# A change to a kernel

A Trainium2 kernel in raw Bass. Each change is traced through the code before it is run; then its result is given, and at the end why.

## The inputs

From the reference program:

~~~python
D_MODEL = 1024
BATCH = 1
SEQ = 512
DEPTH = 2
GRID_W = 64
CTX_LEN = 256
EPS = 1e-6
ATTN_Q_BLOCK = 128
NA_HEADS = 4
NA_HEAD_DIM = 64
NA_WIN_H = 8
NA_WIN_W = 16
NA_WIDTH = NA_HEADS * NA_HEAD_DIM
MLA_HEADS = 4
MLA_Q_RANK = 256
MLA_KV_RANK = 128
MLA_NOPE_DIM = 64
MLA_ROPE_DIM = 32
MLA_V_DIM = 64
MLA_WIDTH = MLA_HEADS * MLA_V_DIM
ROPE_THETA = 10000.0
GLA_HEADS = 4
GLA_DK = 64
GLA_DV = 128
GLA_KW = GLA_HEADS * GLA_DK
GLA_VW = GLA_HEADS * GLA_DV
GLA_GATE_RANK = 16
GLA_TAU = 16.0
GLA_CHUNK = 64
N_BRANCH = 3
N_EXPERTS = 16
EXPERT_FF = 1024
EC_CAPACITY = 2
IN_SIZES = (NA_WIDTH, NA_WIDTH, NA_WIDTH,
            MLA_Q_RANK, MLA_KV_RANK, MLA_ROPE_DIM,
            GLA_KW, GLA_KW, GLA_VW, GLA_GATE_RANK, GLA_GATE_RANK, GLA_VW,
            D_MODEL, D_MODEL, D_MODEL)
D_IN = sum(IN_SIZES)
kernel_name = 'hybrid_na_mla_gla_ec_diffusion_block'
_drawn_inputs = setup_inputs
def setup_inputs(seed: int = 0) -> dict:
    key = jax.random.key(seed)
    ks = iter(jax.random.split(key, 32))
    def nrm(shape, std):
        return jax.random.normal(next(ks), shape, jnp.float32) * std
    def gain(shape):
        return 1.0 + nrm(shape, 0.02)
    D = D_MODEL
    return {
        'x': nrm((BATCH, SEQ, D), 1.0),
        'c': nrm((BATCH, D), 1.0),
        'ctx': nrm((BATCH, CTX_LEN, D), 1.0),
        'c_ctx': nrm((D,), 1.0),
        'ada_w': nrm((DEPTH, D, 6 * D), 0.5 * D ** -0.5),
        'ada_b': nrm((DEPTH, 6 * D), 0.01),
        'norm1': gain((DEPTH, D)),
        'norm2': gain((DEPTH, D)),
        'w_in': nrm((DEPTH, D, D_IN), D ** -0.5),
        'na_rpb': nrm((DEPTH, NA_HEADS, 2 * NA_WIN_H - 1, 2 * NA_WIN_W - 1), 0.1),
        'mla_q_norm': gain((DEPTH, MLA_Q_RANK)),
        'mla_w_uq': nrm((DEPTH, MLA_Q_RANK, MLA_HEADS * (MLA_NOPE_DIM + MLA_ROPE_DIM)), MLA_Q_RANK ** -0.5),
        'mla_kv_norm': gain((DEPTH, MLA_KV_RANK)),
        'mla_w_ukv': nrm((DEPTH, MLA_KV_RANK, MLA_HEADS * (MLA_NOPE_DIM + MLA_V_DIM)), MLA_KV_RANK ** -0.5),
        'gla_w_af': nrm((DEPTH, GLA_GATE_RANK, GLA_KW), GLA_GATE_RANK ** -0.5),
        'gla_b_af': 1.0 + nrm((DEPTH, GLA_KW), 0.5),
        'gla_w_ab': nrm((DEPTH, GLA_GATE_RANK, GLA_KW), GLA_GATE_RANK ** -0.5),
        'gla_b_ab': 1.0 + nrm((DEPTH, GLA_KW), 0.5),
        'gla_o_norm': gain((DEPTH, GLA_DV)),
        'w_br_a': nrm((DEPTH, NA_WIDTH, D), NA_WIDTH ** -0.5),
        'w_br_b': nrm((DEPTH, MLA_WIDTH, D), MLA_WIDTH ** -0.5),
        'w_br_c': nrm((DEPTH, GLA_VW, D), GLA_VW ** -0.5),
        'w_out': nrm((DEPTH, D, D), D ** -0.5),
        'moe_router': nrm((DEPTH, D, N_EXPERTS), D ** -0.5),
        'moe_w_gate': nrm((DEPTH, N_EXPERTS, D, EXPERT_FF), D ** -0.5),
        'moe_w_up': nrm((DEPTH, N_EXPERTS, D, EXPERT_FF), D ** -0.5),
        'moe_w_down': nrm((DEPTH, N_EXPERTS, EXPERT_FF, D), EXPERT_FF ** -0.5),
        'final_norm': gain((D,)),
    }
def setup_inputs(seed=0):
    import zlib
    import numpy as np
    out = dict(_drawn_inputs(seed))
    spreads = {}
    factors = {'ada_b': 4.844,
     'norm1': 7.158,
     'norm2': 6.112,
     'na_rpb': 8.0,
     'mla_q_norm': 8.0,
     'mla_kv_norm': 8.0,
     'gla_o_norm': 8.0,
     'final_norm': 3.116}
    for name, (base, spread) in spreads.items():
        noise = np.random.default_rng([zlib.crc32(name.encode()), seed]).standard_normal(out[name].shape)
        drawn = base * np.exp(spread * noise) if base else spread * noise
        out[name] = __import__('jax').numpy.asarray(drawn.astype(out[name].dtype))
    for name, factor in factors.items():
        out[name] = (out[name] * factor).astype(out[name].dtype)
    return out
~~~

## The kernel

This version passes the check below. Parts that the changes do not touch are left out, as marked.

~~~python
from contextlib import ExitStack
import numpy as np
import concourse.bass as bass
from concourse import mybir
F32 = mybir.dt.float32
F32R = mybir.dt.float32r
ALU = mybir.AluOpType
ACT = mybir.ActivationFunctionType
AX_X = mybir.AxisListType.X
P = 128
D = 1024
KD = D // P
# ... lines 13 to 23 left out
DQK = DH + ROPE
# ... lines 25 to 29 left out
CAPL, CAPC = 2 * SEQ // E, 2 * CTX // E
GE = 4
ROWS = CAPL + CAPC
# ... lines 33 to 38 left out
def pair_steps():
    out = [("gu", 0, kp) for kp in range(4)]
    for j in range(GE):
        out += [("gu", j + 1, kp) for kp in range(4)] if j + 1 < GE else []
        out += [("down", j, kp) for kp in range(4)]
    return out
PAIR_STEPS = pair_steps()
PAIR_LOADS = [(j, matrix, kp) for what, j, kp in PAIR_STEPS for matrix in (("gate", "up") if what == "gu" else ("down",))]
# ... lines 47 to 49 left out
def pair_used(what, j):
    return PAIR_SLOTS + PAIR_LOADS.index((j, "up" if what == "gu" else "down", 3)) + 1
def pair_turned_after(n):
    what, j, kp = PAIR_STEPS[n]
    return (j - 1 if what == "gu" and kp == 0 and j else j + 1 if (what, j, kp) == ("down", GE - 2, 3) else None)
# ... lines 55 to 70 left out
K_ID, K_TRI, K_IOTA, K_WIN, K_COS, K_SIN, K_ONE, K_ROW = 0, 128, 384, 448, 512, 640, 768, 896
# ... lines 72 to 101 left out
def hybrid_kernel(nc, a, out):
    ctx = ExitStack()
    with ctx:
# ... lines 105 to 159 left out
        ident = cst[:, K_ID:K_ID + P]
# ... lines 161 to 226 left out
        g_hid = carve(ringf, 0, 512)
        g_rows = [carve(ringf, 2, D), carve(ringf, 6, D), carve(ar, 85, D)]
# ... lines 229 to 236 left out
        c_hidT, c_xg, c_act = carve(ar, 64, KD, ROWS), carve(ar, 67, KD, GE, ROWS), carve(ar, 79, 3, 512)
        fin_row = carve(ar, 90, D)
        fin = carve(ar, 4, SEQ // P, D)
        ps = [ctx.enter_context(nc.psum_tensor(f"ps{i}", [P, 512], F32)) for i in range(8)]
# ... lines 241 to 245 left out
        ADA = {"first": 8, "na": 20, "mla": 7, "route": 13}
# ... lines 247 to 321 left out
        MIX_AT = ([("na", u, place) for u in range(24) for place in (0, 1)] + [("lat", t, place) for t in range(NT) for place in (0, 1)]
# ... lines 323 to 421 left out
        gu_silu, hid_ok = sem("gu_silu"), sem("hid_ok")
        hidT_up, hidT_act = sem("hidT_up"), sem("hidT_act")
        ye_ok, sc_up, x_ok = sem("ye_ok"), sem("sc_up"), sem("x_ok")
        fin_ok, stored = sem("fin_ok"), sem("stored")
        dve_own, act_own = sem("dve_own"), sem("act_own")
        turn_own = sem("turn_own")
        lgT_ok = sem("lgT_ok")
        NJ = [sum(len(v) for v in projections(l).values()) for l in range(DEPTH)]
        NSEG = [len(segments(l)) for l in range(DEPTH)]
        NQ = [len(q_tiles(l)) for l in range(DEPTH)]
        UNITS = [H * n for n in NQ]
        NORMS = [n for l in range(DEPTH) for n in (NT, NQ[l])] + [SEQ // P]
        CTX_NORMS = [n for l in range(DEPTH) for n in (1, NSEG[l] - 1)]
        def col(row):
            return vT[:, row:row + 1]
        cosr, sinr = [cst[:, at:at + 128].rearrange("p (t r) -> p t r", r=ROPE) for at in (K_COS, K_SIN)]
        XG_DVE = (3, 5, 7)
        def scaled_by(g, dt):
# ... lines 440 to 448 stand in the diff
            at = 3 + GE * (g % 2) + j
            return row_at[:, at:at + 1]
        def x_back(ti):
            return pair_in[ti], 16 * slot_landings(DEPTH - 1, ti)
        def slot_landings(l, slot):
            loads = sum(len(range(slot, TURNS * PER_TURN, slots)) for slots in SLOTS_OF[:l] if slot < slots)
            return loads + max(1, LATE_SLOTS.count(slot)) + (1 if l and slot < NT else 0)
        def slot_count(l, j, slots):
            return sum(1 for k in range(KD) if k % slots == j % slots) * l + j // slots + 1
        def tile(t):
            return slice(t * P, (t + 1) * P)
        def jobs_done(eng, l, name):
            n = last_job(l, name)
# ... lines 462 to 469 left out
        def before(name, l):
            if name in ATTENTION:
                return sum(ATTENTION[name](i // 2) for i in range(l))
            return sum(COUNTS[name](i) if callable(COUNTS[name]) else COUNTS[name] for i in range(l))
# ... lines 474 to 509 left out
        COUNTS = {
# ... lines 511 to 523 left out
            "lg_up": 2, "gu_silu": 2 * E, "hid_ok": 2 * E, "hidT_up": 2 * E, "hidT_act": 2 * E, "ye_ok": 2 * E, "turn_own": lambda l: (2 + l) * TURNS,
# ... lines 525 to 535 left out
        def _(sp):
# ... lines 537 to 601 left out
            def pair_loads(l, g):
                for i, (j, matrix, kp) in enumerate(PAIR_LOADS):
# ... lines 604 to 616 left out
                    src = a["moe_w_" + matrix][l, bass.ds(g * GE + j, 1), kp * 256:kp * 256 + 256, :]
# ... lines 618 to 661 left out
        def _(pool):
            nc.gpsimd.memset(mst[:, :, :], 1.0)
            nc.gpsimd.memset(router[:, KD, :], 0.0).then_inc(p_used, PAIR_SLOTS)
            def rows_fetched(g):
                if g:
                    pool.wait_ge(xg_up, KD * g)
                for p in range(3):
                    pool.wait_ge(row_at_ok, 4 * g + p + 1)
                    nc.gpsimd.indirect_dma_start(g_rows[p], None, xn2_spill, bass.IndirectOffsetOnAxis(row_at[:, p:p + 1], 0)).then_inc(rows_in, 16)
            def rows_added(g, j):
                pool.wait_ge(ye_ok, g * 8 + 2 * j + 2)
                if g or j:
                    pool.wait_ge(scattered, 16 * (GE * g + j))
                nc.gpsimd.indirect_dma_start(x_acc, bass.IndirectOffsetOnAxis(slot_row(g, j)[0:ROWS, :], 0), ye[j][0:ROWS, :], None,
# ... lines 676 to 684 left out
            for l in range(DEPTH):
# ... lines 686 to 689 left out
                if l:
                    pool.wait_ge(ye_ok, before("ye_ok", l))
# ... lines 692 to 728 left out
        def _(pe):
            mm, tr = nc.tensor.matmul, nc.tensor.transpose
            def modulation_products(events):
                for h, k in events:
                    alone = h >= ada_first("na")
                    if k is None:
                        pe.wait_ge(ada_copied, h + 1)
                        for c in range(2):
                            last = tr(ada_bank(h)[:, 256 + P * c:256 + P * c + ADA_ROWS], ada_row[0:ADA_ROWS, tile(c)], ident[0:ADA_ROWS, 0:ADA_ROWS])
# ... lines 738 to 749 left out
                    last = mm(ada_bank(h)[r:r + 2, 0:256], silc[:, :, k], w[:, k, :],
# ... lines 751 to 753 left out
            def late_product(h):
# ... lines 755 to 758 left out
                for k in range(KD):
                    r = 32 * (k % ADA_COLS)
                    last = mm(to[r:r + 2, :], silc[:, :, k], w[:, k, :], start=k < ADA_COLS, stop=k >= KD - ADA_COLS)
                last.then_inc(ada_up, 1)
            def late_turned(h):
                pe.wait_ge(ada_copied, h + 1)
                pe.wait_ge(ada_raw, h)
                for c in range(2):
                    last = mm(late_sums(h)[1][:, 2 * c:2 * c + 2], ada_row[0:ADA_ROWS, tile(c)], group_sum[0:ADA_ROWS, :], start=True, stop=True)
# ... lines 768 to 785 left out
            def project_step(l, name, i, k, bank):
# ... lines 787 to 795 left out
                for at, (stationary, moving) in enumerate(parts):
                    last = mm(to, stationary, moving, start=at == 0 and k == 0, stop=at == 2 and k == KD - 1)
# ... lines 798 to 805 left out
            def mix_steps(l, stage, u, place):
# ... lines 807 to 813 left out
                for k in range(KD // 2 * half, KD // 2 * (half + 1)):
                    if k == 0:
                        split_there(l, NJ[l] + i)
                        first = i == 0 or MIX_AT[l][2 * i][0] != MIX_AT[l][2 * i - 1][0]
                        if i > (0 if l == 0 or first else 1):
                            pe.wait_ge(mix_copied, before("mix_copied", l) + (i if l == 0 or first else i - 1))
                    for n, (w, h) in enumerate(((w_hi, h_hi), (w_hi, h_lo), (w_lo, h_hi))):
                        last = mm(to, w[:, k, cols], h[:, k, seg], start=n == 0 and k == 0, stop=n == 2 and k == KD - 1)
                    if k == KD - 1:
                        last.then_inc(mix_up, 1)
            def norm_and_first_jobs(l):
                s, done = 2 * l, 2 * KD * l
                def turned(k):
                    if k >= 2:
                        pe.wait_ge(h_hi_ok, done + 2 * (k - 2) + 2)
                        pe.wait_ge(h_raw_ok, done + 2 * (k - 2) + 2)
                    for t in range(CT, NT):
                        last = tr(ps[2 + k % 2][:, tile(t - CT)], xn1[:, t, tile(k)], ident)
                    last.then_inc(hl_up, 1)
                    for t in range(CT):
# ... lines 834 to 840 stand in the diff
                split_there(l, 0)
                if l:
                    kept_running(ps[0], 2)
                for k in range(KD):
                    pe.wait_ge(h_lo_ok, KD * l + k + 1)
                    for n, (name, i) in enumerate((("ga", 0), ("ga", 1), ("gqk", 0), ("gqk", 1))):
                        project_step(l, name, i, k, ps[(0, 1, 6, 7)[n]])
                    if k + 2 < KD:
                        turned(k + 2)
            def kept_running(bank, n):
                for _ in range(n):
                    mm(bank[:, :], ident, cst[:, 0:512], start=True, stop=True)
            def norm_transposes(l):
# ... lines 854 to 857 left out
                else:
                    kept_running(ps[6], 5)
                pe.wait_ge(xn_ok, sum(NORMS[:s + 1]))
                def logits(ks):
                    for k in ks:
                        pe.wait_ge(h_lat, before("h_lat", l) + k + 1)
                        last = mm(ps[0][32 * (k % 4):32 * (k % 4) + 32, :], routers[:, E * k:E * k + 32], hT[:, k, LAT], start=k < 4, stop=k >= 4)
                    if CTX_NORMS[s]:
                        for k in ks:
                            pe.wait_ge(h_ctx, before("h_ctx", l) + k + 1)
                            last = mm(ps[1][32 * (k % 4):32 * (k % 4) + 32, 0:CTX], routers[:, E * k:E * k + 32], hT[:, k, CX],
# ... lines 869 to 871 left out
                for k in range(KD):
                    if k >= 2:
                        pe.wait_ge(h_lat, before("h_lat", l) + k - 1)
                    for t in range(CT, NT):
                        last = tr(ps[2 + k % 2][:, tile(t - CT)], xn2[:, t, tile(k)], ident)
                    last.then_inc(hl_up, 1)
                    if CTX_NORMS[s]:
                        if k >= 2:
                            pe.wait_ge(h_ctx, before("h_ctx", l) + k - 1)
                        for t in range(CT):
                            last = tr(ps[4 + k % 2][:, tile(t)], xn2[:, t, tile(k)], ident)
# ... lines 883 to 886 left out
            def modulation(l):
                pe.wait_ge(cst_in, 16)
                pe.wait_ge(vec_in, before("vec_in", l) + 160)
                if l:
                    pe.wait_ge(ye_ok, before("ye_ok", l))
                tr(ps[1][:, 0:R_ALL], vecs[0:R_ALL, :], ident[0:R_ALL, 0:R_ALL]).then_inc(vecs_up, 1)
                if l == 0:
                    pe.wait_ge(silu_ok, 1)
                    modulation_products(ada_events("first", 0, 1))
                    pe.wait_ge(ada_raw, ADA["first"])
# ... lines 897 to 910 left out
            def decay_logits(l, u):
# ... lines 912 to 915 left out
                for i, seg in enumerate((LAT, CX)):
                    if u:
                        pe.wait_ge(z_dve, before("z_dve", l) + 2 * (u - 1) + i + 1)
                    mm(ps[4 + i][:, 0:seg.stop - seg.start], w_decay[0:2 * RANK, d, tile(kt)], aT[0:2 * RANK, seg],
                       start=True, stop=True).then_inc(z_up, 1)
            def keys_end(l, u):
# ... lines 922 to 924 left out
                for t in range(CT, NT):
                    last = tr(ps[6][:, tile(t - CT)], k_end[u % 2][:, tile(t)], ident)
                last.then_inc(ke_up, 1)
                for t in range(CT):
                    last = tr(ps[7][:, tile(t)], k_end[u % 2][:, tile(t)], ident)
                last.then_inc(ke_up, 1)
            def chunk_states(l):
# ... lines 932 to 934 left out
                for i in range(KV_STEPS):
                    if i >= 2:
                        pe.wait_ge(state_ok, before("state_ok", l) + 2 * (i - 2) + 2)
                    for h in range(H):
                        for d in range(2):
                            c = order(d)[i]
                            t, r = c // 2, C * (c % 2)
                            last = mm(ps[4 + 2 * d + i % 2][64 * (h % 2):64 * (h % 2) + 64, tile(h // 2)],
# ... lines 943 to 952 left out
            def gla_outputs(l):
# ... lines 954 to 956 left out
                def scores(k):
# ... lines 958 to 960 left out
                    for d in range(2):
                        for e in range(2):
                            r = slice(64 * e, 64 * e + 64)
                            last = mm(ps[e][:, tile(d)], kd[r, d, j, tile(t)], qd[r, d, j, tile(t)], start=True, stop=True)
                    last.then_inc(a_up, 2)
                def values(k):
# ... lines 967 to 971 left out
                    for e in range(2):
                        h = 2 * j + e
                        mm(ps[2 + e][:, tile(j)], a_sum[:, e, :], g_v[:, t, h * DV:(h + 1) * DV], start=True, stop=False, skip_group_check=True)
                    for d in range(2):
                        for e, c in ((0, 0), (1, 1), (0, 1), (1, 0)):
                            r = slice(64 * e, 64 * e + 64)
                            last = mm(ps[2 + e][C * c:C * c + C, tile(j)], qd[r, d, j, t * P + C * c:t * P + C * c + C],
                                      states[r, d, 2 * t + c, j, :], start=False, stop=True, skip_group_check=True)
                    last.then_inc(go_up, 2)
                def turn(ti):
# ... lines 982 to 984 left out
                    for h in range(H):
                        last = tr(ps[6 + ti % 2][:, tile(h)], g_o[:, ti % 2, h, :], ident)
# ... lines 987 to 996 left out
            def attention(l, i):
# ... lines 998 to 1001 left out
                def paired_scores(u):
# ... lines 1003 to 1007 left out
                    if t >= CT:
                        for e, (q, kk) in enumerate(operands):
                            mm(ps[2 * e][:, :], q, kk[:, LAT], start=True, stop=True)
                    for e, (q, kk) in enumerate(operands):
                        mm(ps[2 * e + 1][:, 0:CTX], q, kk[:, CX], start=True, stop=True).then_inc(s_up, 1)
                def scores(u):
# ... lines 1014 to 1018 left out
                    q, kk = qT[0:DQK, h, tile(t)], kT[0:DQK, h, :]
                    if u >= 2:
                        pe.wait_ge(s_exp, before("s_exp", idx) + u - 1)
                    if t >= CT:
                        mm(ps[2 * (u % 2)][:, :], q, kk[:, LAT], start=True, stop=True)
                    mm(ps[2 * (u % 2) + 1][:, 0:CTX], q, kk[:, CX], start=True, stop=True).then_inc(s_up, 1)
                def turn_latent(u):
                    pe.wait_ge(s_exp, before("s_exp", idx) + u + 1)
                    if us[u][1] >= CT:
                        if lats[u] >= 2:
                            pe.wait_ge(p_act, before("p_act", idx) + lats[u] - 1)
                        for t in range(CT, NT):
                            last = tr(ps[4][:, tile(t - CT)], prob[:, u % 2, tile(t)], ident)
                        last.then_inc(p_lat, 1)
                def turn_context(u):
# ... lines 1034 to 1037 left out
                    for t in range(CT):
                        last = tr(ps[5][:, tile(t)], prob[:, u % 2, tile(t)], ident)
                    last.then_inc(p_up, 1)
                def values(p):
# ... lines 1042 to 1046 left out
                    for kt in keys:
                        for e in range(2):
                            h = us[2 * p + e][0]
                            v = nav[:, kt, 64 * h:64 * h + 64] if i == 0 else mv[:, kt, h, :]
                            mm(ps[5][64 * e:64 * e + 64, 256:384], v, probT[:, e, kt, :], start=kt == 0, stop=kt == keys[-1])
                    pe.wait_ge(sum_ok, before("sum_ok", idx) + 2 * p + 2)
                    for e in range(2):
                        last = mm(ps[5][64 * e:64 * e + 64, 384:512], ones[:, 0:64], sum_diag[:, e, :], start=True, stop=True)
# ... lines 1055 to 1072 left out
            def latent_heads(l):
                pe.wait_ge(mla_n, before("mla_n", l) + NT)
                n = 0
                for f in range(3):
                    for seg in ((LAT, CX) if f == 2 else segments(l)):
# ... lines 1078 to 1080 left out
                        for t in tiles:
                            last = tr(ps[n % 4][:, tile(t - tiles[0])], dqb[:, t, tile(f)], ident)
# ... lines 1083 to 1086 left out
                def up(t):
                    if t >= 2:
                        pe.wait_ge(qk_tok, before("qk_tok", l) + t - 1)
                    if t in q_tiles(l):
                        for k in range(2):
                            mm(ps[4 + 2 * (t % 2)][:, 0:H * DQK], dqnT[:, k, tile(t)], w_uq[:, k, :], start=k == 0, stop=k == 1)
                    mm(ps[5 + 2 * (t % 2)][:, :], dkvnT[:, tile(t)], w_ukv, start=True, stop=True).then_inc(qk_up, 1)
                def turn(t):
                    pe.wait_ge(qk_tok, before("qk_tok", l) + t + 1)
                    if t in q_tiles(l):
                        if t > q_tiles(l)[0]:
                            pe.wait_ge(qkT_act, before("qkT_act", l) + t - q_tiles(l)[0])
                        for h in range(H):
                            tr(ps[0][0:DQK, tile(h)], q_tok[:, h, :], ident)
                    if t:
                        pe.wait_ge(qkT_dve, before("qkT_dve", l) + t)
                    for h in range(H):
                        last = tr(ps[1][0:DQK, tile(h)], k_tok[:, h, :], ident)
                    last.then_inc(qkT_up, 1)
                up(0)
                for t in range(NT):
                    if t + 1 < NT:
                        up(t + 1)
# ... lines 1110 to 1114 left out
            def merge(l):
                q = 0
                for j in range(KD):
                    for si, seg in enumerate(segments(l)):
                        size = seg.stop - seg.start
                        for b, kts in enumerate(BRANCH_TILES):
# ... lines 1121 to 1124 left out
                            for k in kts:
# ... lines 1126 to 1128 left out
                                for i, (w, x) in enumerate(((hi, oT_hi), (hi, oT_lo), (lo, oT_hi))):
                                    last = mm(ps[2 * (q % 4) + 1][:, 0:size], w, x[:, k, seg], start=i == 0 and k == kts[0],
# ... lines 1131 to 1135 left out
                for half in range(2):
                    hi, lo = out_hi_at[half], out_low(half)
                    for t in q_tiles(l):
                        if q >= 4:
                            pe.wait_ge(y_ok, before("y_ok", l) + q - 3)
                        for n, k in enumerate(range(KD) if half else OUT_K):
# ... lines 1142 to 1145 left out
                            for i, (y, w) in enumerate(((y_hi, hi), (yT_lo, hi), (y_hi, lo))):
                                last = mm(ps[2 + q % 4][:, :], y[:, k, tile(t)], w[:, k, :], start=i == 0 and n == 0,
# ... lines 1148 to 1157 left out
            def gate_row_product(l, n):
# ... lines 1159 to 1161 left out
                mm(ps[n % 2][:, :], ones, diag.rearrange("p a b -> p (a b)"), start=True, stop=True).then_inc(grow_up, 1)
            def route(l):
# ... lines 1164 to 1166 left out
                for t in q_tiles(l):
                    bank, at = (ps[2], t - CT) if t >= CT else (ps[3], t)
                    last = tr(bank[:, LG_ROWS * at:LG_ROWS * at + LG_ROWS], lgT[0:LG_ROWS, tile(t)], ident[0:LG_ROWS, 0:LG_ROWS])
# ... lines 1170 to 1174 left out
                for t in q_tiles(l):
                    bank, r, at = (ps[1], 0, t - CT) if t >= CT else (ps[2], 0, t)
                    last = tr(bank[r:r + E, tile(at)], aff[:, t, :], ident)
                last.then_inc(affT_up, 1)
                if l == 0:
# ... lines 1180 to 1183 left out
                    kept_running(ps[5], 3)
                    pe.wait_ge(ada_raw, 48)
                else:
                    kept_running(ps[6], 15)
                pe.wait_ge(top_ok, before("top_ok", l) + 1)
                for t in q_tiles(l):
                    r, at = (0, t - CT) if t >= CT else (32, t)
                    last = tr(ps[3 if t >= CT else 4][:, t * E:(t + 1) * E], slotT[r:r + E, tile(at)], ident[r:r + E, r:r + E])
                last.then_inc(slot_up, 1)
            def pair_arrived(l, g, i):
                n = g * PER_TURN + i
                slot = n % SLOTS_OF[l]
                pe.wait_ge(pair_in[slot], 16 * (slot_landings(l, slot) + n // SLOTS_OF[l] + 1))
            def experts_in_groups(l):
                GATHER_AT = ((0, 1), (2, 3), (4, 5), (6, 7))
                def gate_up(g, j, first, final):
                    for kp in range(4):
                        i = PAIR_LOADS.index((j, "gate", kp))
                        pair_arrived(l, g, i)
                        pair_arrived(l, g, i + 1)
                        gate, up = raw_pair(l, g, i), raw_pair(l, g, i + 1)
# ... lines 1205 to 1217 stand in the diff
                def down(g, j, gathers=False):
                    for dt in GATHER_AT[0] if gathers else ():
                        gather(g + 1, dt)
                    pe.wait_ge(hidT_act, before("hidT_act", l) + g * 8 + (2 * j + 2))
                    if 0 < j < GE - 1:
                        pe.wait_ge(ye_ok, before("ye_ok", l) + g * 8 + 2 * j)
                    first_half, second_half, rest = down_banks(j)
                    for kp in range(4):
                        i = PAIR_LOADS.index((j, "down", kp))
                        for dt in GATHER_AT[kp] if gathers and kp else ():
                            gather(g + 1, dt)
                        pair_arrived(l, g, i)
                        for kk in range(2):
                            k = 2 * kp + kk
                            w, flags = raw_pair(l, g, i)[:, kk, :], dict(start=k == 0, stop=k == KD - 1)
                            rows = [c_hidT[:, k, 32 * b:32 * b + 32] for b in range(3)]
                            for b in range(3):
                                mm(first_half[32 * b:32 * b + 32, :], rows[b], w[:, 0:512], **flags)
                            mm(second_half[96:128, 0:256], rows[0], w[:, 768:1024], **flags)
                            mm(first_half[96:128, 0:256], rows[1], w[:, 768:1024], **flags)
                            for b in range(3):
                                mm(second_half[32 * b:32 * b + 32, 0:256], rows[b], w[:, 512:768], **flags)
                            last = mm(rest[96:128, 0:256], rows[2], w[:, 768:1024], **flags)
                        last.then_inc(p_used, 1)
                def hidden_turned(g, j):
                    pe.wait_ge(hid_ok, before("hid_ok", l) + g * 8 + (2 * j + 2))
                    if g and j == 0:
                        pe.wait_ge(ye_ok, before("ye_ok", l) + g * 8)
                    for b, rows in enumerate((c_act[0:ROWS, 0, :], g_hid[0:ROWS, :])):
                        for k in range(4):
                            last = tr(ps[4 + b][:, k * ROWS:(k + 1) * ROWS], rows[:, tile(k)], ident[0:ROWS, 0:ROWS])
                        last.then_inc(hidT_up, 1)
                def slots_found(g, ps_of=range(3)):
                    pe.wait_ge(sel_ok, before("sel_ok", l) + g + 1)
                    for p in ps_of:
                        t0, n = (CT, 4) if p < 2 else (0, CT)
                        for t in range(n):
                            pick = g_sel[0][:, t, 2 * p:2 * p + 2, :] if p < 2 else g_sel[1][:, t, :, :]
                            last = mm(ps[slot_bank(g, p)][:, 384 + 5 * p:389 + 5 * p], pick.rearrange("p a b -> p (a b)").bitcast(F32), turn_w[:, t0 + t, :],
                                      start=t == 0, stop=t == n - 1)
                        last.then_inc(slots_up, 1)
                def gather(g, dt):
                    if dt == 0:
                        pe.wait_ge(rows_in, 48 * g + 48)
# ... lines 1262 to 1276 stand in the diff
                        if j == 2 and not final:
                            pe.wait_ge(weights_ok, g + 2)
                            pe.wait_ge(row_at_ok, 4 * g + 8)
                        hidden_turned(g, j)
                    down(g, GE - 1, gathers=not final)
                slots_found(0)
                kept_running(ps[3], 6)
                for dt in range(KD):
                    gather(0, dt)
                pe.wait_ge(weights_ok, 1)
                pe.wait_ge(row_at_ok, 4)
                turn(0, True, False)
                for g in range(1, TURNS - 1):
                    turn(g, False, False)
                turn(TURNS - 1, False, True)
                kept_running(ps[0], 7)
            def experts_paired(l):
                nq = 2 * NQ[l]
                gelu_banks = [[ps[0], ps[1]], [ps[2], ps[3]]]
                def gate_up(g, n):
                    _, j, kp = PAIR_STEPS[n]
                    i = PAIR_LOADS.index((j, "gate", kp))
                    if kp == 0 and j >= 2:
                        pe.wait_ge(hid_ok, before("hid_ok", l) + g * 8 + (2 * (j - 2) + 2))
                    pair_arrived(l, g, i)
                    pair_arrived(l, g, i + 1)
                    for kk in range(2):
                        k = 2 * kp + kk
                        if kk and pair_turned_after(n) is not None:
                            hidden_there(g, pair_turned_after(n))
                        for half in range(2):
                            bank = gelu_banks[j % 2][half]
                            for c in range(2):
                                last = mm(bank[64 * c:64 * c + 64, :], p_xg[:, k, j, :],
                                          raw_pair(l, g, i + c)[:, kk, 512 * half:512 * half + 512],
                                          start=k == 0, stop=k == KD - 1)
                    last.then_inc(p_used, 2)
                def down(g, n):
                    _, j, kp = PAIR_STEPS[n]
                    i = PAIR_LOADS.index((j, "down", kp))
                    if kp == 0:
                        pe.wait_ge(hidT_act, before("hidT_act", l) + g * GE + (j + 1))
                        if j:
                            pe.wait_ge(ye_ok, before("ye_ok", l) + g * 8 + 2 * j)
                    pair_arrived(l, g, i)
                    for kk in range(2):
                        k = 2 * kp + kk
                        if kk and pair_turned_after(n) is not None:
                            hidden_there(g, pair_turned_after(n))
                        for half in range(2):
                            last = mm(ps[5][64 * half:64 * half + 64, :], p_hidT[:, k, :],
                                      raw_pair(l, g, i)[:, kk, 512 * half:512 * half + 512], start=k == 0, stop=k == KD - 1)
                    last.then_inc(p_used, 1)
                def hidden_there(g, j):
                    pe.wait_ge(hid_ok, before("hid_ok", l) + g * 8 + (2 * j + 2))
                    if j:
                        pe.wait_ge(hidT_act, before("hidT_act", l) + g * GE + j)
                def hidden_turned(j):
                    for k in range(KD):
                        last = tr(ps[4][:, k * CAPL:(k + 1) * CAPL], hid[0:CAPL, tile(k)], ident[0:CAPL, 0:CAPL])
                    last.then_inc(hidT_up, 1)
                def gather(g, dt, ahead=False):
# ... lines 1339 to 1343 left out
                    for t in range(4):
                        last = mm(bank[:, 0:GE * CAPL], xn2[:, CT + t, tile(dt)],
                                  sel_l[:, t, :, :].rearrange("p a b -> p (a b)"), start=t == 0, stop=t == 3)
                    last.then_inc(xg_up, 1)
                def selection_turned(g, first):
                    pe.wait_ge(sel_ok, before("sel_ok", l) + g + 1)
                    if not first:
                        pe.wait_ge(x_ok, before("x_ok", l) + g * nq)
                    for p in range(2):
                        for t in range(4):
                            last = tr(ps[6 + p][:, tile(t)], selw_l[:, t, 2 * p:2 * p + 2, :].rearrange("p a b -> p (a b)"), ident)
                        last.then_inc(selT_up, 1)
                def scatter(g, q):
                    if q == 0:
                        pe.wait_ge(ye_ok, before("ye_ok", l) + g * 8 + 8)
# ... lines 1359 to 1362 left out
                    for p in range(2):
                        last = mm(ps[6 + q % 2][:, :], selT_l[:, p, tile(t - CT)], ye_l[:, p, cols], start=p == 0, stop=p == 1)
                    last.then_inc(sc_up, 1)
                def last_scatter(p, q):
                    m = p * nq + q
                    if q == 0:
                        pe.wait_ge(ye_ok, before("ye_ok", l) + (TURNS - 1) * 8 + 4 * p + 4)
# ... lines 1370 to 1373 left out
                    mm(ps[6 + q % 2][:, :], selT_l[:, p, tile(t - CT)], ye_l[:, p, cols], start=True, stop=True).then_inc(sc_up, 1)
                def turn(g, first, final):
                    if not first:
                        pe.wait_ge(xg_sum_ok, before("xg_sum_ok", l) + g * KD + KD)
                    for n, (what, j, kp) in enumerate(PAIR_STEPS):
                        if first and n < 4:
# ... lines 1380 to 1383 left out
                        if pair_turned_after(n) is not None:
                            hidden_turned(pair_turned_after(n))
                        if not first and n < nq:
                            scatter(g - 1, n)
                        if n == PAIR_SEL:
                            selection_turned(g, first)
                        if final and PAIR_EARLY <= n < PAIR_EARLY + nq:
                            last_scatter(0, n - PAIR_EARLY)
                        if not final and n >= PAIR_GATHER:
                            if n == PAIR_GATHER:
                                pe.wait_ge(hid_ok, before("hid_ok", l) + g * 8 + 8)
# ... lines 1395 to 1421 left out
        def _(act):
# ... lines 1423 to 1474 left out
            def modulated_high(l):
                for k in range(KD):
                    for i, (up, seg, bank) in enumerate(((hl_up, LAT, ps[2 + k % 2]), (hc_up, CX, ps[4 + k % 2]))):
                        act.wait_ge(up, KD * 2 * l + k + 1 if i == 0 else KD * sum(CTX_NORMS[:2 * l]) + k + 1)
# ... lines 1479 to 1529 left out
                    act.wait_ge(p_lat, before("p_lat", idx) + sum(t >= CT for _, t in us[:u + 1]))
                    if u >= 2:
                        act.wait_ge(o_up, before("o_up", idx) + u // 2)
                    do(probT[:, u % 2, CT:NT, :].rearrange("p a b -> p (a b)"), ps[4][:, :], ACT.Copy).then_inc(p_act, 1)
                for u in range(n + 1):
                    if u < n:
                        exps(u)
                    if u >= 1:
                        copy(u - 1)
                    mix_split(l, ("na", "mla")[i], u)
                    if i == 0:
                        latents_squared(l, u)
            def grouped(l):
                def silu(g, j):
# ... lines 1544 to 1552 stand in the diff
                        act.wait_ge(p_used, before("p_used", l) + g * PER_TURN + pair_used("down", j - 1))
                    for b in range(2):
                        act.wait_ge(hidT_up, before("hidT_up", l) + g * 8 + (2 * j + b + 1))
                        do(c_hidT[:, 4 * b:4 * b + 4, :], ps[4 + b][:, 0:4 * ROWS].rearrange("p (a b) -> p a b", a=4), ACT.Copy
                           ).then_inc(hidT_act, 1)
                def gathered(g, dt):
# ... lines 1559 to 1565 stand in the diff
                    act.wait_ge(row_at_ok, 4 * g + 4)
                    if g >= 2:
                        act.wait_ge(ye_ok, before("ye_ok", l) + (g - 1) * 8)
                    for j in range(GE):
                        w, at = slot_w[:, g % 2, j, :], 384 + 5 * (j // 2) + j
                        lat, ctx_rows = ps[slot_bank(g, j // 2)][:, at:at + 1], ps[slot_bank(g, 2)][:, 394 + j:395 + j]
                        r, c = 64 * (j % 2), 32 * j
                        do(w[0:64, 0:1], lat[r:r + 64, :], ACT.Copy)
                        do(w[64:96, 0:1], ctx_rows[c:c + 32, :], ACT.Copy)
                        do(w[96:128, 0:1], lat[r:r + 32, :], ACT.Copy)
                        do(w[96:128, 1:2], lat[r + 32:r + 64, :], ACT.Copy)
                        last = do(w[96:128, 2:3], ctx_rows[c:c + 32, :], ACT.Copy)
                    last.then_inc(weights_ok, 1)
                def turn(g, final):
# ... lines 1580 to 1594 left out
            def paired(l):
                def silu(g, j):
                    act.wait_ge(p_used, before("p_used", l) + g * PER_TURN + pair_used("gu", j))
                    for half in range(2):
                        if j:
                            act.wait_ge(hid_ok, before("hid_ok", l) + g * 8 + (2 * (j - 1) + half + 1))
                        do(g_act[64:128, half, :], ps[2 * (j % 2) + half][0:64, :], ACT.Silu).then_inc(gu_silu, 1)
# ... lines 1602 to 1615 left out
                def turn(g, final):
                    for n, (what, j, kp) in enumerate(PAIR_STEPS):
                        if what == "gu" and kp == 3:
# ... lines 1619 to 1631 left out
            for l in range(DEPTH):
                if l == 0:
                    act.wait_ge(vecs_ok, 1)
                    do(silc[:, :, :], vT[:, R_C:R_C + 16].rearrange("p (a b) -> p a b", a=2), ACT.Silu).then_inc(silu_ok, 1)
# ... lines 1636 to 1690 left out
                for ti, t in enumerate(q_tiles(l)):
                    do(g_og[:, t, :], g_og[:, t, :], ACT.Silu).then_inc(og_silu, 1)
# ... lines 1693 to 1812 left out
        def _(dve):
# ... lines 1814 to 1934 left out
            def attention(l, i):
# ... lines 1936 to 1961 left out
                def inverted(u):
# ... lines 1963 to 1969 left out
                    v.tensor_scalar(sum_diag[:, u % 2, :], ident, st[:, c + 6:c + 7], None, ALU.mult).then_inc(sum_ok, 1)
# ... lines 1971 to 1985 left out
                    mix_taken(l, ("na", "mla")[i], u)
                    if 1 <= u <= n:
                        inverted(u - 1)
                        copy(u - 1)
                    if i == 0:
                        latents_scaled(l, u)
            def turned(l, ti):
                t = q_tiles(l)[ti]
                dve.wait_ge(goT_up, before("goT_up", l) + ti + 1)
                v.tensor_scalar(oT[:, 4:8, tile(t)], ps[6 + ti % 2][:, :].rearrange("p (h n) -> p h n", h=H), col(R_ON), None,
                                ALU.mult).then_inc(goT_ok, 1)
            def grouped(l):
                def hidden(g, j):
# ... lines 1999 to 2008 stand in the diff
                    dve.wait_ge(weights_ok, g + 1)
                    if g:
                        dve.wait_ge(scattered, 16 * (GE * (g - 1) + j + 1))
                    y, w = ye[j], slot_w[:, g % 2, j, :]
                    first_half, second_half, rest = down_banks(j)
                    def kept(rows, cols, part, gate):
                        r, c, n = gate
                        return v.scalar_tensor_tensor(y[rows, cols], part, w[r, c:c + 1], gate5[r, n:n + cols.stop - cols.start], ALU.mult, ALU.mult)
                    own, other = slice(0, ROWS), slice(96, 128)
                    kept(slice(64, 96), slice(768, 1024), rest[other, 0:256], (other, 2, 512))
                    kept(own, slice(0, 512), first_half[own, :], (own, 0, 0)).then_inc(ye_ok, 1)
                    kept(own, slice(512, 768), second_half[own, 0:256], (own, 0, 512))
                    kept(slice(0, 32), slice(768, 1024), second_half[other, 0:256], (other, 0, 768))
                    kept(slice(32, 64), slice(768, 1024), first_half[other, 0:256], (other, 1, 768)).then_inc(ye_ok, 1)
                def one_hot(g, first):
                    if not first:
                        dve.wait_ge(slots_up, 3 * g)
                    v.tensor_copy(turn_s[:, 0, :, :], slot[:, :, bass.ds(g * GE, GE)]).then_inc(turn_own, 1)
                    if first:
# ... lines 2028 to 2034 left out
                    last.then_inc(sel_ok, 1)
                def rows_found(g):
                    for p in range(3):
                        dve.wait_ge(slots_up, 3 * g + (3 if g else p + 1))
                        v.tensor_copy(row_at[:, p:p + 1], ps[slot_bank(g, p)][:, 388 + 5 * p:389 + 5 * p]).then_inc(row_at_ok, 1)
                    if g >= 2:
                        dve.wait_ge(scattered, 16 * GE * (g - 1))
                    for j in range(GE):
                        at = 388 + 5 * (j // 2)
                        v.tensor_copy(slot_row(g, j)[0:64, :], ps[slot_bank(g, j // 2)][64 * (j % 2):64 * (j % 2) + 64, at:at + 1])
                        last = v.tensor_copy(slot_row(g, j)[64:96, :], ps[slot_bank(g, 2)][32 * j:32 * j + 32, 398:399])
                    last.then_inc(row_at_ok, 1)
                def gathered(g, dt):
# ... lines 2048 to 2054 stand in the diff
                    hidden(g, 0)
                    for j in range(1, GE):
                        if j == 2 and not final:
                            rows_found(g + 1)
                        hidden(g, j)
                        results(g, j - 1)
                        if not final and j == 1:
                            one_hot(g + 1, False)
                    if not final:
                        for dt in XG_DVE:
                            gathered(g + 1, dt)
                    results(g, GE - 1)
                one_hot(0, True)
                rows_found(0)
# ... lines 2069 to 2077 left out
            def paired(l):
                q0, nq = q_tiles(l)[0], 2 * NQ[l]
                def hidden(g, j):
                    if j:
                        dve.wait_ge(hidT_up, before("hidT_up", l) + g * GE + j)
                    for half in range(2):
                        dve.wait_ge(gu_silu, before("gu_silu", l) + g * 8 + (2 * j + half + 1))
                        v.tensor_tensor(hid[0:CAPL, 512 * half:512 * half + 512], g_act[64:128, half, :],
                                        ps[2 * (j % 2) + half][64:128, :], ALU.mult).then_inc(hid_ok, 1)
                def results(g, j):
                    dve.wait_ge(p_used, before("p_used", l) + g * PER_TURN + pair_used("down", j))
                    r = 64 * (j % 2)
                    for half in range(2):
                        cols = slice(512 * half, 512 * half + 512)
                        v.tensor_tensor(ye_l[r:r + 64, j // 2, cols], ps[5][64 * half:64 * half + 64, :],
                                        gate5[64 * half:64 * half + 64, cols], ALU.mult).then_inc(ye_ok, 1)
                def one_hot(g, first):
                    if not first:
# ... lines 2096 to 2117 left out
                def turn(g, first, final):
                    for n, (what, j, kp) in enumerate(PAIR_STEPS):
                        if what == "gu" and kp == 3:
                            hidden(g, j)
                        if what == "down" and kp == 3:
                            results(g, j)
                        if not first and n < nq:
# ... lines 2125 to 2145 left out
            for l in range(DEPTH):
# ... lines 2147 to 2150 left out
                if l == 0:
# ... lines 2152 to 2154 left out
                    events = ada_events("first", 0, 1)
                    late = events.index((ADA["first"] - 2, 0))
# ... lines 2157 to 2159 left out
                dve.wait_ge(ada_raw, (ADA["first"], 32)[l])
# ... lines 2161 to 2307 left out
                if l == 0:
                    link(v.tensor_reduce(group_sum[:, :], ident.rearrange("p (g s) -> p s g", s=32)[:, 0:2, :], AX_X, ALU.add))
# ... lines 2310 to 2345 left out
                def diagonal(n):
# ... lines 2347 to 2350 left out
                    v.tensor_tensor(diag, ident.unsqueeze(1).to_broadcast([P, 4, P]),
# ... lines 2352 to 2440 left out
~~~

## The check

Each version is built for the chip and then run in the instruction-level simulator with its race detector on. The run must end, and the outputs must be finite and agree with the reference within bounds. A version can fail by a data race, a semaphore race, a deadlock, NaN or inf, wrong values, a read of memory that it has not written, or a refusal by the build. The simulator fills memory that was never written with NaN and refuses most reads of bytes that still belong to an earlier tile.

## Change 1, to the kernel above

~~~diff
--- before.py
+++ after.py
@@ -440,9 +440,13 @@
             mine = [d for d in range(KD) if (d in XG_DVE) == (dt in XG_DVE)]
             return (xg_odd_ok if dt in XG_DVE else xg_sum_ok), g * len(mine) + (mine.index(dt) + 1)
         def down_banks(j):
-            return [ps[n] for n in ((6, 7, 3) if j < GE - 1 else (4, 5, 2))]
+            return [ps[n] for n in ((0, 1, 2) if j < GE - 1 else (4, 5, 3))]
+        def up_banks(j):
+            return [ps[n] for n in ((3, 6, 7) if j else (0, 1, 2))]
         def gather_banks(g):
             return 2 if g else 3
+        def gather_bank(g, dt):
+            return ps[6 + dt % 2] if g else ps[dt % 3]
         def slot_bank(g, p):
             return 5 if g else 5 + p
         def slot_row(g, j):
@@ -834,7 +838,7 @@
                         last = tr(ps[4 + k % 2][:, tile(t)], xn1[:, t, tile(k)], ident)
                     last.then_inc(hc_up, 1)
                 if l:
-                    kept_running(ps[0], 24)
+                    kept_running(ps[0], 17)
                 pe.wait_ge(xn_ok, sum(NORMS[:s + 1]))
                 turned(0)
                 turned(1)
@@ -1205,13 +1209,15 @@
                         for kk in range(2):
                             k = 2 * kp + kk
                             for r, w in enumerate((gate[:, kk, 0:512], up[:, kk, 0:512], gate[:, kk, 512:1024])):
-                                if g and (j, k, r) == (0, 0, 2):
-                                    pe.wait_ge(ye_ok, before("ye_ok", l) + g * 8 - 1)
+                                if g and j < 2 and (k, r) == (0, 0):
+                                    pe.wait_ge(ye_ok, before("ye_ok", l) + g * 8 - 2 + j)
                                 for b in range(3):
-                                    mm(ps[r][32 * b:32 * b + 32, :], c_xg[:, k, j, 32 * b:32 * b + 32], w, start=k == 0, stop=k == KD - 1)
-                                last = mm(ps[r][96:128, :], c_xg[:, k, j, 32 * r:32 * r + 32], up[:, kk, 512:1024],
+                                    mm(up_banks(j)[r][32 * b:32 * b + 32, :], c_xg[:, k, j, 32 * b:32 * b + 32], w, start=k == 0, stop=k == KD - 1)
+                                last = mm(up_banks(j)[r][96:128, :], c_xg[:, k, j, 32 * r:32 * r + 32], up[:, kk, 512:1024],
                                           start=k == 0, stop=k == KD - 1)
                         last.then_inc(p_used, 2)
+                        if (j, kp) == (1, 1):
+                            hidden_turned(g, 0)
                         if j == 2 and kp and not final:
                             pe.wait_ge(hidT_act, before("hidT_act", l) + g * 8 + 4)
                             slots_found(g + 1, (kp - 1,))
@@ -1262,15 +1268,12 @@
                     if dt >= gather_banks(g):
                         pe.wait_ge(*scaled_by(g, dt - gather_banks(g)))
                     for p in range(3):
-                        last = tr(ps[dt % gather_banks(g)][:, tile(p)], g_rows[p][:, tile(dt)], ident)
+                        last = tr(gather_bank(g, dt)[:, tile(p)], g_rows[p][:, tile(dt)], ident)
                     last.then_inc(xg_up, 1)
                 def turn(g, first, final):
                     pe.wait_ge(*scaled_by(g, KD - 2))
                     pe.wait_ge(*scaled_by(g, KD - 1))
                     gate_up(g, 0, first, final)
-                    if first:
-                        kept_running(ps[3], 4)
-                    hidden_turned(g, 0)
                     for j in range(1, GE):
                         gate_up(g, j, first, final)
                         down(g, j - 1)
@@ -1544,9 +1547,9 @@
                     act.wait_ge(p_used, before("p_used", l) + g * PER_TURN + pair_used("gu", j))
                     if j:
                         act.wait_ge(hidT_up, before("hidT_up", l) + g * 8 + 2 * j)
-                    do(c_act[0:96, 0, :], ps[0][0:96, :], ACT.Silu).then_inc(gu_silu, 1)
+                    do(c_act[0:96, 0, :], up_banks(j)[0][0:96, :], ACT.Silu).then_inc(gu_silu, 1)
                     for b in range(3):
-                        last = do(c_act[96:128, b, :], ps[2][32 * b:32 * b + 32, :], ACT.Silu)
+                        last = do(c_act[96:128, b, :], up_banks(j)[2][32 * b:32 * b + 32, :], ACT.Silu)
                     last.then_inc(gu_silu, 1)
                 def hidden_copied(g, j):
                     if j:
@@ -1559,7 +1562,7 @@
                     act.wait_ge(xg_up, before("xg_up", l) + g * KD + (dt + 1))
                     for s in range(2):
                         c, n = ((0, CAPL), (CAPL, CAPC))[s]
-                        last = do(c_xg[:, dt, :, c:c + n], ps[dt % gather_banks(g)][:, GE * c:GE * (c + n)].rearrange("p (a b) -> p a b", a=GE),
+                        last = do(c_xg[:, dt, :, c:c + n], gather_bank(g, dt)[:, GE * c:GE * (c + n)].rearrange("p (a b) -> p a b", a=GE),
                                   ACT.Identity, scale=scl[:, 1, dt, s:s + 1], bias=modT[l][:, 24 + dt, s:s + 1])
                     last.then_inc(xg_sum_ok, 1)
                 def weights_kept(g):
@@ -1999,10 +2002,10 @@
                     if j:
                         dve.wait_ge(hidT_up, before("hidT_up", l) + g * 8 + 2 * j)
                     dve.wait_ge(gu_silu, before("gu_silu", l) + g * 8 + (2 * j + 1))
-                    v.tensor_tensor(c_act[0:ROWS, 0, :], c_act[0:ROWS, 0, :], ps[1][0:ROWS, :], ALU.mult).then_inc(hid_ok, 1)
+                    v.tensor_tensor(c_act[0:ROWS, 0, :], c_act[0:ROWS, 0, :], up_banks(j)[1][0:ROWS, :], ALU.mult).then_inc(hid_ok, 1)
                     dve.wait_ge(gu_silu, before("gu_silu", l) + g * 8 + (2 * j + 2))
                     for b in range(3):
-                        last = v.tensor_tensor(g_hid[32 * b:32 * b + 32, :], c_act[96:128, b, :], ps[b][96:128, :], ALU.mult)
+                        last = v.tensor_tensor(g_hid[32 * b:32 * b + 32, :], c_act[96:128, b, :], up_banks(j)[b][96:128, :], ALU.mult)
                     last.then_inc(hid_ok, 1)
                 def results(g, j):
                     dve.wait_ge(p_used, before("p_used", l) + g * PER_TURN + pair_used("down", j))
@@ -2048,7 +2051,7 @@
                     dve.wait_ge(xg_up, g * KD + (dt + 1))
                     for s in range(2):
                         c, n = ((0, CAPL), (CAPL, CAPC))[s]
-                        last = v.tensor_scalar(c_xg[:, dt, :, c:c + n], ps[dt % gather_banks(g)][:, GE * c:GE * (c + n)].rearrange("p (a b) -> p a b", a=GE),
+                        last = v.tensor_scalar(c_xg[:, dt, :, c:c + n], gather_bank(g, dt)[:, GE * c:GE * (c + n)].rearrange("p (a b) -> p a b", a=GE),
                                                scl[:, 1, dt, s:s + 1], modT[l][:, 24 + dt, s:s + 1], ALU.mult, ALU.add)
                     last.then_inc(xg_odd_ok, 1)
                 def turn(g, first, final):
~~~

### Trace

1. The diff, hunk by hunk.
 - `down_banks`: (6,7,3)/(4,5,2) becomes (0,1,2) for j<3 and (4,5,3) for j=3.
 - New `up_banks`: (0,1,2) for j=0, (3,6,7) for j=1..3.
 - New `gather_bank`: `ps[6 + dt % 2]` for g>0, `ps[dt % 3]` for g=0.
 - `kept_running(ps[0], 24)` becomes 17 on the layer-1 path.
 - `gate_up`: outputs go to `up_banks(j)`. The `ye_ok` wait moves to (k,r)=(0,0) for j=0 and 1, with value 8g-2+j. `hidden_turned(g, 0)` is inserted after step (1,1).
 - `gather`: bank only.
 - PE `turn`: `kept_running(ps[3], 4)` and the early `hidden_turned(g, 0)` are removed.
 - ACT `silu` and `gathered`, DVE `hidden` and `gathered`: bank names only.

2. Do writers and readers agree on banks? Gate/up products go to `up_banks(j)[r]`. `silu` reads [0][0:96] and the three quadrants of [2]; `hidden` reads [1][0:96] and [b][96:128]. `results` obtains its banks from `down_banks(j)`. Both gather readers use `gather_bank(g, dt)`. The names match, and the operands remain PSUM reads by ACT and DVE, with one PSUM input per DVE instruction.

3. PE order in a turn: gu0 (banks 0,1,2), gu1 steps 0-1 (3,6,7), turned 0 (4,5), gu1 steps 2-3, down0 (0,1,2), turned 1, gu2 (3,6,7), down1 (0,1,2), turned 2, gu3 (3,6,7), down2 (0,1,2), turned 3, down3 (4,5,3) with gathers (6,7). `PAIR_STEPS` has the same gu/down order, so `p_used` counts hold; the inserted transposes come after `last.then_inc(p_used, 2)`.

4. Turn 0 start. Gather 0 fills banks 0,1,2, with a wait on scaling three trips earlier; the turn waits `scaled_by(g, 6)` and `scaled_by(g, 7)`. With `XG_DVE = (3, 5, 7)`, 6 is the last ACT trip and 7 the last DVE trip, so every reader is covered before gu0. Slot results in banks 5,6,7 are read before `weights_ok` 1 and `row_at_ok` 4, which PE waits for; gu1 may then take 6 and 7.

5. Turn g=1 start, gu0 in banks 0,1,2: their last readers are `results(0, 2)`. The wait is `ye_ok` 8-2=6 from the layer's start. Two increments per result make 6 the end of j=2. Ordered.

6. gu1 at g=1 in bank 3: last used as `rest` of down3. The wait is 8-2+1=7, the first increment of `results(0, 3)`. That increment sits on `kept(own, slice(0, 512), ...)`, after the `rest` read in the DVE's FIFO. The Trainium skill states ACT and DVE queues are strict FIFO. Banks 6 and 7 held gathers, already covered by step 4's two waits.

7. `hidden_turned(g, 0)` in banks 4,5: down3 of turn g-1 used these, and its wait `ye_ok` 8g covers both halves. It also waits `hid_ok` 8g+2. Could that wait deadlock inside gu1? `hidden(g, 0)` needs `gu_silu` 8g+2, which needs only gu0 in `p_used`; DVE reaches it after `results(g-1, 3)`, whose down3 precedes on PE. `weights_ok` g+1 was already awaited by PE in the earlier turn. No cycle in printed lines; the ACT turn order is left out.

8. down0 overwrites banks 0,1,2, read by silu 0 and hidden 0. `hidden_turned(g, 0)` precedes it with `hid_ok` 8g+2, and hidden's second increment follows the second `gu_silu`. Closed. down1 and down2 wait `ye_ok` 8g+2 and 8g+4 through `if 0 < j < GE - 1`.

9. gu2 and gu3 rewrite 3,6,7 after `hidden_turned(g, 1)` and `hidden_turned(g, 2)` wait `hid_ok` 8g+4 and 8g+6. down3 in bank 3 and gathers in 6,7 follow `hid_ok` 8g+8. Banks 4,5 for down3 follow `hidT_act` 8g+8. Gather dt=2 waits on dt=0's scaling, the same bank 6.

10. Slots in bank 5, columns 384 and up: `slots_found(g+1)` runs during gu2 after `hidT_act` 8g+4; readers finish before `weights_ok` g+2 and `row_at_ok` 4g+8, awaited before turned 2 touches bank 5. Unchanged and still sound.

11. What touches the renamed banks outside the turns? After the final turn stands the untouched line `kept_running(ps[0], 7)`, seven full 128x512 writes to bank 0. Formerly bank 0 was last read by hidden 3, which `hidden_turned(g, 3)` covers. Now bank 0 is `first_half` of down2, read by `results(TURNS-1, 2)`.

12. Is that read ordered before the line? The DVE body is `hidden(g, j)` then `results(g, j - 1)`; at j=3, hidden 3 comes first and results 2 afterwards. `hid_ok` 8g+8 therefore fires before results 2 and proves nothing of it. PE's later waits: `hidT_act` 8g+8, which rests on ACT copies after `hidT_up` and on down2's `p_used`; and `pair_arrived`. down3 skips the `ye_ok` wait because j=3 fails `0 < j < GE - 1`. `gathers=not final` is false, so no `scaled_by` wait occurs. The usual protection, `ye_ok` 8g-2 in the next gu0, has no next turn.

13. Could a transitive path exist? `hidT_act` is incremented by ACT `hidden_copied`, whose printed waits are `p_used` and `hidT_up`; neither follows DVE results 2. `pair_in` comes from weight loads whose issuing waits are partly left out; the ring is recycled by `p_used`, a PE count. No printed edge leads from `results(g, 2)` to the warm-up matmuls. results 2 reads `first_half[own, :]` and `first_half[other, 0:256]`, all four quadrants of bank 0, so the overlap is complete.

14. Would time separate them? down3 puts 64 matmuls between, so DVE probably finishes and values may survive. That is timing rather than order; results 2 also waits on `scattered`, so it can be late. The skill's PSUM page says the chip does not arbitrate a PE write against a DVE read in one bank and quadrant.

15. The remaining places: the 17 warm-up matmuls only shorten an existing run on bank 0, after layer 1's `ye_ok` wait in `modulation`. The removed `kept_running(ps[3], 4)` carries no wait.

16. Weighing: the in-turn rotation is ordered on every bank. The one fault found is the warm-up write to bank 0 at the end of the grouped layer, against the DVE read of down2 in the last turn. A race detector that follows semaphores should report it as a data race. The residual doubt is an unseen wait in the weight loads.

Verdict before the run: it fails with a data race (chance of passing: 12 in 100).

### Result

The version failed with a data race.

~~~text
PsumBankConflict: PSUM bank conflict (core 0): PE WRITE(ps0) and the earlier DVE READ(ps0) both use PSUM bank 0, partitions 0-31, and nothing orders them: the earlier instruction is DVE instruction #1292 and engine PE is only synchronized with DVE instructions through #1290.
Prior Instruction I-20569 : DVE TensorScalarPtr out=[dt.float32@hT_set+2048:[[6144, 96], [1, 512]]] in=[dt.float32@ps0_set:[[512, 96], [1, 512]], dt.float32@slot_w_set+18:[[24, 96], [1, 1]], dt.float32@ring_set+6656:[[8192, 96], [1, 512]]] op0=AluOpType.mult reverse0=False op1=AluOpType.mult reverse1=False apply_transpose=False is_tensor_scalar_addr=False is_scalar_tensor_tensor=True is_tensor_tensor_scan=False negate_second_output=False  update:S[ye_ok]++1
Current Instruction I-10517 :  PE Matmult out=[dt.float32@ps0_set:[[512, 128], [1, 512]]] in=[dt.float32@cst_set:[[902, 128], [1, 512]], dt.float32@cst_set:[[902, 128], [1, 128]]] start_tensor_calc=True stop_tensor_calc=True tile_size=(128, 128) tile_position=(0, 0) 
~~~

## Trying a fix

Steps 11 to 13 found this: the PE write to ps0 is `kept_running(ps[0], 7)`; DVE #1292 is the last turn's `results` 2; `hid_ok` orders only through #1290. The warm-up needs a bank already released. Bank 6 is, through `hidden_turned(g, 3)`; another wait would delay PE.

~~~diff
--- before.py
+++ after.py
@@ -1293,5 +1293,5 @@
                     turn(g, False, False)
                 turn(TURNS - 1, False, True)
-                kept_running(ps[0], 7)
+                kept_running(ps[6], 7)
             def experts_paired(l):
                 nq = 2 * NQ[l]
~~~

In the last turn bank 6 holds only gate/up products; `hidden` 3 reads them before `hid_ok` 8g+8, which PE awaits before down3, and no gather follows. Layer 1 restarts bank 6 with `start`, on PE itself. No count or space changes. The remaining risk is a later fault that this one hid, or a left-out user of bank 6; both look small. Chance of passing: 90 in 100.

The patched version passed the check.

The run confirms that bank 6 was free for the last warm-up; the patched version was not run on a chip. The patch cures the fault: the seven matmuls remain, no wait is added and the rotation is kept whole. By the printed lines bank 7 would serve too, since `hid_ok` of j = 3 covers it likewise; that was not run. The try's "another wait would delay PE" is untested: a wait for result 2 delays PE only if that result is still unfinished.

## Why change 1 failed

A quadrant of a PSUM bank may be written again by PE only after its last reader, and DVE runs `hidden(g, 3)` before `results(g, 2)`, so a wait on the first does not cover the second. Before the change, bank 0 held only gate/up and gather outputs there; its last reader was hidden 3, covered by `hidden_turned(g, 3)`'s `hid_ok` wait.

On a chip, the PSUM page has a PE write and a DVE read of one bank and quadrant at once raise `PSUM_COLLISION`; whether they meet in time is not run, but nothing prevents it.

The trace in hindsight. Steps 11 to 13 decided it.

Step 14 is false in "down3 puts 64 matmuls between": per k there are 3 + 1 + 1 + 3 + 1 = 9, and 8 k give 72, besides the transposes of `hidden_turned(g, 3)`.

The open doubt, an unseen wait in the weight loads, is settled: none orders the pair. Step 7 left the ACT turn order unseen; the patched version, with the same rotation, ran to its end. Step 13 rested partly on left-out lines.

To carry over. When PSUM banks are reassigned inside a loop, check every untouched writer after the last trip, warm-up matmuls included, against the bank's new last reader, since the wait that protected it may sit only in the next trip.
